# A change to a kernel

A Trainium2 kernel in Tile for eight cores. Each change is traced through the code before it is run; then its result is given, and at the end why.

## The inputs

From the reference program:

~~~python
D_MODEL = 4096
BATCH = 1
SEQ = 256
DEPTH = 1
CHUNK = 64
WINDOW = 128
WIN_CHUNKS = WINDOW // CHUNK
ATTN_HEAD_DIM = 128
ATTN_Q_HEADS = D_MODEL // 256
ATTN_KV_HEADS = ATTN_Q_HEADS // 4
ATTN_WIDTH = ATTN_Q_HEADS * ATTN_HEAD_DIM
KV_WIDTH = ATTN_KV_HEADS * ATTN_HEAD_DIM
HGRN_HEADS = D_MODEL // 256
HGRN_EXPAND = 128
HGRN_HEAD_V = 128
HGRN_WIDTH = HGRN_HEADS * HGRN_EXPAND
HGRN_V_WIDTH = HGRN_HEADS * HGRN_HEAD_V
SPLITS = (ATTN_WIDTH, KV_WIDTH, KV_WIDTH, ATTN_WIDTH,
          HGRN_WIDTH, HGRN_WIDTH, HGRN_V_WIDTH, HGRN_V_WIDTH,
          D_MODEL, D_MODEL)
N_IN = int(sum(SPLITS))
SPLIT_POINTS = tuple(int(p) for p in np.cumsum(SPLITS)[:-1])
EPS = 1e-6
kernel_name = "hybrid_swa_sink_hgrn2_gated_merge"
_drawn_inputs = setup_float32
def setup_float32(seed: int = 0) -> dict:
    key = jax.random.key(0)
    ks = jax.random.split(key, 10)
    f32 = jnp.float32
    x = jax.random.normal(ks[0], (BATCH, SEQ, D_MODEL), f32)
    norm_gain = 1.0 + 0.02 * jax.random.normal(ks[1], (DEPTH, D_MODEL), f32)
    w_in = jax.random.normal(ks[2], (DEPTH, D_MODEL, N_IN), f32) * D_MODEL ** -0.5
    attn_sinks = 0.5 * jax.random.normal(ks[3], (DEPTH, ATTN_Q_HEADS), f32)
    lb_logits = jax.random.normal(ks[4], (DEPTH + 1, HGRN_WIDTH), f32)
    hgrn_norm_gain = 1.0 + 0.02 * jax.random.normal(ks[5], (DEPTH, HGRN_V_WIDTH), f32)
    w_up_attn = jax.random.normal(ks[6], (DEPTH, ATTN_WIDTH, D_MODEL), f32) * ATTN_WIDTH ** -0.5
    w_up_hgrn = jax.random.normal(ks[7], (DEPTH, HGRN_V_WIDTH, D_MODEL), f32) * HGRN_V_WIDTH ** -0.5
    w_out = jax.random.normal(ks[8], (DEPTH, D_MODEL, D_MODEL), f32) * D_MODEL ** -0.5
    final_norm_gain = 1.0 + 0.02 * jax.random.normal(ks[9], (D_MODEL,), f32)
    return {"x": x, "norm_gain": norm_gain, "w_in": w_in, "attn_sinks": attn_sinks,
            "lb_logits": lb_logits, "hgrn_norm_gain": hgrn_norm_gain,
            "w_up_attn": w_up_attn, "w_up_hgrn": w_up_hgrn, "w_out": w_out,
            "final_norm_gain": final_norm_gain}
def setup_float32(seed=0):
    import zlib
    import numpy as np
    out = dict(_drawn_inputs(seed))
    spreads = {}
    factors = {'norm_gain': 5.871, 'attn_sinks': 8.0, 'hgrn_norm_gain': 8.0, 'final_norm_gain': 2.81}
    for name, (base, spread) in spreads.items():
        noise = np.random.default_rng([zlib.crc32(name.encode()), seed]).standard_normal(out[name].shape)
        drawn = base * np.exp(spread * noise) if base else spread * noise
        out[name] = __import__('jax').numpy.asarray(drawn.astype(out[name].dtype))
    for name, factor in factors.items():
        out[name] = (out[name] * factor).astype(out[name].dtype)
    return out
def setup_inputs():
    return {k: jnp.asarray(v).astype(jnp.bfloat16) for k, v in setup_float32(0).items()}
~~~

## The kernel

This version passes the check below.

~~~python
import numpy as np
import concourse.bass as bass
from concourse import mybir
from concourse.masks import make_identity
from concourse.libnrt import PhysicalAddress, get_dma_mask_from_physical, logical_to_physical_core_id
BF = mybir.dt.bfloat16
F32 = mybir.dt.float32
U8 = mybir.dt.uint8
ALU = mybir.AluOpType
ACT = mybir.ActivationFunctionType
AX = mybir.AxisListType
C8 = ("core_a", "core_b", "hbm")
EPS = 1e-6
SCALE = 128 ** -0.5
LEVELS = [64, 32, 16, 8, 4, 2, 1]
def input_shard_spec():
    return {
        "attn_sinks": (None, C8),
        "lb_logits": (None, C8),
        "hgrn_norm_gain": (None, C8),
        "w_up_attn": (None, None, C8),
        "w_up_hgrn": (None, None, C8),
    }
def _level_masks():
    s = np.arange(128)[:, None]
    t = np.arange(128)[None, :]
    m = np.zeros((128, len(LEVELS) + 2, 64), np.uint8)
    for i, h in enumerate(LEVELS):
        right = (np.arange(128) // h) % 2 == 1
        m[:, i] = ((s // (2 * h) == t // (2 * h)) & ((s // h) % 2 == 0))[:, right]
    m[:, len(LEVELS):] = np.eye(128, dtype=np.uint8).reshape(128, 2, 64)
    return m
def kernel(tc, ins, outs):
    nc = tc.nc
    ET = mybir.EngineType
    SP, VE, SE, TE, PL = ET.SP, ET.DVE, ET.Activation, ET.PE, ET.Pool
    V, S, P, PE, SY = nc.vector, nc.scalar, nc.gpsimd, nc.tensor, nc.sync
    x = ins["x"][0]
    w_in = ins["w_in"][0]
    out = outs[0][0]
    pid = SY.partition_id()
    pidv = V.partition_id()
    masks_d = nc.inline_tensor(_level_masks(), name="masks_d")
    G8 = [list(range(8))]
    with (
        tc.sbuf_pool(name="cst", bufs=1) as c,
        tc.sbuf_pool(name="strm", bufs=6) as strm,
        tc.sbuf_pool(name="tmp", bufs=2) as tmp,
        tc.psum_pool(name="pj", bufs=3) as pj,
        tc.psum_pool(name="sm", bufs=3) as smp,
        tc.psum_pool(name="po", bufs=2) as po,
    ):
        ev_kv = c.tile([128, 8, 256], BF, name="ev_kv")
        ev_a = c.tile([128, 8, 512], BF, tag="ev_a", name="ev_a")
        ev_b = c.tile([128, 8, 512], BF, tag="ev_b", name="ev_b")
        ev_y = [c.tile([128, 8, 256], BF, name=f"ev_y{j}") for j in range(4)]
        ev_o = [c.tile([128, 8, n + 2], BF, name=f"ev_o{t}") for t, n in enumerate((512, 262, 262))]
        shared = [ev_kv[:], ev_a[:], ev_b[:]] + [e[:] for e in ev_y] + [e[:] for e in ev_o]
        ones_b = c.tile([128, 128], BF, name="ones_b")
        V.memset(ones_b[:], 1.0)
        prm = c.tile([32, 128], BF, name="prm")
        prm2 = c.tile([6, 128], BF, name="prm2")
        identb = c.tile([128, 128], BF, name="identb")
        xr = c.tile([128, 2, 4096], BF, tag="xr", name="xr")
        xv = x.rearrange("(t p) d -> p t d", p=128)
        make_identity(nc, identb[:])
        wf = [strm.tile([128, 16, 256], BF, tag="w", name=f"wf{i}") for i in range(2)]
        wqb = [strm.tile([128, 16, 256], BF, tag="w", name=f"wqb{i}") for i in range(2)]
        def xload(eng, i):
            eng.dma_start(out=xr[:, :, 512 * i:512 * i + 512], in_=xv[:, :, 512 * i:512 * i + 512])
        def head_load(w, col, k, n):
            SY.dma_start(out=w[k // 16][:, k % 16:k % 16 + n, :], in_=w_in[128 * k:128 * k + 128 * n, bass.ds(pid * 256 + col, 256)].rearrange("(k p) n -> p k n", p=128))
        with tc.manual_schedule(engines={SP, SE}):
            S.dma_start(out=prm[:], in_=ins["norm_gain"][0].rearrange("(k p) -> k p", p=128))
            xload(SY, 0)
            xload(SY, 1)
            xload(S, 2)
            for i in range(8):
                head_load(wf, 7168, 4 * i, 4)
                if i < 7:
                    head_load(wqb, 5120, 4 * i, 4)
                if i < 5:
                    xload(SY, i + 3)
            head_load(wqb, 5120, 28, 2)
            head_load(wqb, 5120, 30, 2)
            S.dma_start(out=prm2[0:4, :], in_=ins["lb_logits"][:, :].rearrange("l (h p) -> (l h) p", p=128))
            S.dma_start(out=prm2[4:6, :], in_=ins["hgrn_norm_gain"][0].rearrange("(h p) -> h p", p=128))
        xres = c.tile([128, 2, 256], BF, name="xres")
        def wload_in(col, ncols, k0, nk, name, parts=1):
            t = strm.tile([128, nk, ncols], BF, tag="w", name=name)
            n = nk // parts
            for i in range(parts):
                k1 = k0 + n * i
                SY.dma_start(out=t[:, n * i:n * i + n, :], in_=w_in[128 * k1:128 * (k1 + n), bass.ds(col, ncols)].rearrange("(k p) n -> p k n", p=128))
            return t
        ones_f = c.tile([128, 128], F32, name="ones_f")
        P.memset(ones_f[:], 1.0)
        epsc = c.tile([128, 2], F32, name="epsc")
        P.memset(epsc[:, 0:1], EPS)
        P.memset(epsc[:, 1:2], 128 * EPS)
        warm = c.tile([128, 2], F32, name="warm")
        S.activation(warm[:], epsc[:], ACT.Sqrt)
        AT = c.tile([128, 4, 128], BF, name="AT")
        P.memset(AT[:], 0.0)
        vmix = c.tile([128, 2, 128], BF, name="vmix")
        P.memset(vmix[:], 0.0)
        masks = c.tile([128, len(LEVELS) + 2, 64], U8, name="masks")
        sinkb = c.tile([128, 2], BF, name="sinkb")
        gainT = c.tile([128, 32], F32, name="gainT")
        ssq = c.tile([128, 2, 4], F32, name="ssq")
        xT = c.tile([128, 32, 256], BF, tag="xT", name="xT")
        fps = [po.tile([128, 256], F32, tag="o", name=f"fps{h}") for h in range(2)]
        def load_gain():
            prm_ps = smp.tile([128, 32], BF, tag="s", name="prm_ps")
            PE.transpose(prm_ps[:], prm[:], identb[0:32, 0:32])
            V.tensor_copy(gainT[:], prm_ps[:])
        prmT = c.tile([128, 6], F32, name="prmT")
        def load_prm2():
            prm2_ps = smp.tile([128, 6], BF, tag="s", name="prm2_ps")
            PE.transpose(prm2_ps[:], prm2[:], identb[0:6, 0:6])
            V.tensor_copy(prmT[:], prm2_ps[:])
        def xt_group(g):
            for half in range(2):
                pt = smp.tile([128, 2, 256], BF, tag="s", name=f"xT_ps{half}")
                k = 4 * g + 2 * half
                for kk in range(2):
                    for t in range(2):
                        PE.transpose(pt[:, kk, 128 * t:128 * t + 128], xr[:, t, 128 * (k + kk):128 * (k + kk) + 128], identb[:])
                for kk in range(2):
                    V.tensor_scalar(xT[:, k + kk, :], pt[:, kk, :], gainT[:, k + kk:k + kk + 1], None, ALU.mult)
            if g % 2:
                for t in range(2):
                    jk = tmp.tile([128, 1024], BF, tag="jk", name="jk", bufs=1)
                    S.activation(jk[:], xr[:, t, 512 * (g - 1):512 * g + 512], ACT.Square, accum_out=ssq[:, t, g // 2:g // 2 + 1])
        qps = [pj.tile([128, 256], F32, tag="p", name=f"qps{h}") for h in range(2)]
        def fq_group(g):
            for w, pss in ((wf, fps), (wqb, qps)):
                for h in range(2):
                    for k in range(4 * g, 4 * g + 4):
                        PE.matmul(pss[h][:], w[k // 16][:, k % 16, 128 * h:128 * h + 128], xT[:, k, :], start=k == 0, stop=k == 31)
        with tc.manual_schedule(engines={TE, VE, SE}):
            warm_ps = smp.tile([128, 128], F32, tag="s", name="warm_ps")
            def warm_up(n):
                for i in range(n):
                    PE.matmul(warm_ps[:], ones_b[:], ones_b[:], start=True, stop=True)
            warm_up(22)
            load_gain()
            for g in range(9):
                if g < 8:
                    xt_group(g)
                if g == 3:
                    load_prm2()
                if g >= 1:
                    fq_group(g - 1)
            ss = c.tile([128, 2], F32, name="ss")
            V.tensor_reduce(ss[:], ssq[:], AX.X, ALU.add)
            rs = c.tile([128, 2], F32, name="rs")
            S.activation(rs[:], ss[:], ACT.Sqrt, bias=epsc[:, 0:1], scale=1.0 / 4096)
            V.reciprocal(rs[:], rs[:])
            dg = c.tile([128, 2, 2, 128], BF, name="dg")
            for t in range(2):
                V.tensor_scalar(dg[:, 0, t, :], identb[:], rs[:, t:t + 1], None, ALU.mult)
                V.scalar_tensor_tensor(dg[:, 1, t, :], identb[:], rs[:, t:t + 1], dg[:, 0, t, :], ALU.mult, ALU.subtract)
            hg = c.tile([128, 2], F32, name="hg")
            V.tensor_scalar(hg[:], prmT[:, 4:6], 128.0 ** 0.5, None, ALU.mult)
            lb = c.tile([128, 2], F32, name="lb")
            V.tensor_tensor(lb[:], prmT[:, 2:4], prmT[:, 0:2], ALU.subtract)
            S.activation(lb[:], lb[:], ACT.Exp)
            V.tensor_scalar(lb[:], lb[:], 1.0, None, ALU.add)
            V.reciprocal(lb[:], lb[:])
            V.tensor_scalar(lb[:], lb[:], 2.0 ** -63, None, ALU.max)
            lc1 = c.tile([128, 2], F32, name="lc1")
            V.tensor_scalar(lc1[:], lb[:], -0.5, 0.5, ALU.mult, ALU.add)
            lc2 = c.tile([128, 2], F32, name="lc2")
            V.tensor_tensor(lc2[:], lb[:], lc1[:], ALU.add)
        RB = c.tile([128, 256], F32, name="RB")
        RBh = c.tile([128, 256], F32, name="RBh")
        def make_rb():
            rb_ps = smp.tile([128, 256], F32, tag="s", name="rb_ps")
            for i in range(2):
                PE.matmul(rb_ps[:], ones_b[:], dg[:, i, :, :].rearrange("p t n -> p (t n)"), start=i == 0, stop=i == 1)
            V.tensor_scalar(RBh[:], rb_ps[:], 0.5, None, ALU.mult)
            V.tensor_copy(RB[:], rb_ps[:])
        def proj_w(w0, w1, col, hooks={}):
            ps = pj.tile([128, 256], F32, tag="p", name="pj_ps")
            for k in range(32):
                if k in hooks:
                    hooks[k]()
                wt, kk = (w0, k) if w1 is None else ((w0, k) if k < 16 else (w1, k - 16))
                PE.matmul(ps[:], wt[:, kk, col:col + 128], xT[:, k, :], start=k == 0, stop=k == 31)
            return ps
        def wpair(col, name, parts=1):
            return [wload_in(col, 256, 0, 16, name + "0", parts), wload_in(col, 256, 16, 16, name + "1", parts)]
        with tc.collective(replica_groups=G8, shared_outs=shared, sems=12) as cc:
            def bcast(dst, src, i):
                n = cc.remote_dma_broadcast_einops(dst, src, remote_sem=cc.sems[i], repeat="R p f -> S p R f")
                cc.wait_inc(cc.sems[i], n, acquire=[dst])
            fg = tmp.tile([128, 2, 256], F32, tag="f2", name="fg", bufs=4)
            kb = c.tile([128, 2, 256], BF, name="kb")
            def f_evac():
                make_rb()
                ft = tmp.tile([128, 2, 256], F32, tag="f2", name="ft", bufs=4)
                for h in range(2):
                    V.tensor_tensor(ft[:, h, :], fps[h][:], RBh[:], ALU.mult)
                    S.activation(ft[:, h, :], ft[:, h, :], ACT.Tanh)
                    V.tensor_scalar(fg[:, h, :], ft[:, h, :], lc1[:, h:h + 1], lc2[:, h:h + 1], ALU.mult, ALU.add)
                    V.tensor_scalar(kb[:, h, :], fg[:, h, :], -1.0, 1.0, ALU.mult, ALU.add)
            def silu_evac(ps, z, r, h):
                V.tensor_tensor(z[:, h, :], ps[:], RBh[:], ALU.mult)
                th = tmp.tile([128, 256], F32, tag="th", name="th")
                S.activation(th[:], z[:, h, :], ACT.Tanh)
                V.scalar_tensor_tensor(r[:, h, :], th[:], 1.0, z[:, h, :], ALU.add, ALU.mult)
            def silu(col, name, dt, parts=1, hooks=({}, {})):
                w = wpair(col, "w" + name, parts)
                r = c.tile([128, 2, 256], dt, name="r" + name)
                z = tmp.tile([128, 2, 256], F32, tag="f2", name="z" + name, bufs=4)
                for h in range(2):
                    silu_evac(proj_w(w[0], w[1], 128 * h, hooks[h]), z, r, h)
                return r
            with tc.manual_schedule(engines={TE}):
                f_evac()
                qb = c.tile([128, 2, 256], BF, name="rqb")
                zq = tmp.tile([128, 2, 256], F32, tag="f2", name="zqb", bufs=4)
                for h in range(2):
                    silu_evac(qps[h], zq, qb, h)
                gl = tmp.tile([128, 2, 256], F32, tag="f2", name="gl", bufs=4)
                S.activation(gl[:], fg[:], ACT.Ln)
                Gc = c.tile([128, 2, 256], F32, name="Gc")
                for h in range(2):
                    V.tensor_tensor_scan(Gc[:, h, :], ones_f[:, 0:1].to_broadcast([128, 256]), gl[:, h, :], 0.0, ALU.mult, ALU.add)
                w = wpair(pid * 256 + 9216, "wi", 2)
                Vh = c.tile([128, 2, 256], BF, name="Vh")
                for t in range(2):
                    ps = pj.tile([128, 256], F32, tag="p", name="pj_ps")
                    for k in range(32):
                        PE.matmul(ps[:], xT[:, k, 128 * t:128 * t + 128], w[k // 16][:, k % 16, :], start=k == 0, stop=k == 31)
                    V.tensor_scalar(Vh[:, t, :], ps[:], rs[:, t:t + 1], None, ALU.mult)
                Gf = Gc[:].rearrange("p h t -> p (h t)")
                kf_ = kb[:].rearrange("p h t -> p (h t)")
                qf_ = qb[:].rearrange("p h t -> p (h t)")
                AXc = c.tile([128, 2, 128], BF, name="AXc")
                osq = c.tile([128, 2, 256], BF, name="osq")
                oun = c.tile([128, 2, 256], F32, name="oun")
                def level(li):
                    h = ([128] + LEVELS + [0])[li]
                    if h:
                        nb = 512 // (2 * h)
                        Gv = Gf.rearrange("p (b u) -> p b u", u=2 * h)
                        D = tmp.tile([128, nb, 2 * h], F32, tag="D", name="D")
                        V.tensor_tensor(D[:], Gv, Gv[:, :, h - 1:h].to_broadcast([128, nb, 2 * h]), ALU.subtract)
                        E = tmp.tile([128, nb, 2 * h], BF, tag="E", name="E")
                        S.activation(E[:, :, h:], D[:, :, h:], ACT.Exp)
                        S.activation(E[:, :, :h], D[:, :, :h], ACT.Exp, scale=-1.0)
                        T = tmp.tile([128, nb, 2 * h], BF, tag="T", name="T", bufs=3)
                        V.tensor_tensor(T[:, :, h:], E[:, :, h:], qf_.rearrange("p (b u) -> p b u", u=2 * h)[:, :, h:], ALU.mult)
                        V.tensor_tensor(T[:, :, :h], E[:, :, :h], kf_.rearrange("p (b u) -> p b u", u=2 * h)[:, :, :h], ALU.mult)
                        L = R = T[:].rearrange("p b u -> p (b u)")
                    else:
                        L, R = kf_, qf_
                    if h == 128:
                        aps = smp.tile([128, 2, 128], F32, tag="s", name="ax_ps")
                        for hd in range(2):
                            PE.matmul(aps[:, hd, :], L[:, 256 * hd:256 * hd + 128], R[:, 256 * hd + 128:256 * hd + 256], start=True, stop=True)
                        V.tensor_copy(AXc[:], aps[:])
                    elif h:
                        nbi = 64 // h
                        aps = smp.tile([128, 4, nbi, h], F32, tag="s", name="al_ps")
                        for i in range(4):
                            PE.matmul(aps[:, i], L[:, 128 * i:128 * i + 128], T[:, nbi * i:nbi * i + nbi, h:], start=True, stop=True)
                        mk = masks[:, li - 1, :].rearrange("p (b u) -> p b u", u=h).unsqueeze(1).to_broadcast([128, 4, nbi, h])
                        V.copy_predicated(AT[:].rearrange("p i (b u) -> p i b u", u=2 * h)[:, :, :, h:], mk, aps[:])
                    else:
                        aps = smp.tile([128, 4, 128], F32, tag="s", name="al_ps")
                        for i in range(4):
                            PE.matmul(aps[:, i, :], L[:, 128 * i:128 * i + 128], R[:, 128 * i:128 * i + 128], start=True, stop=True)
                        mk = masks[:, len(LEVELS):, :].rearrange("p a b -> p (a b)").unsqueeze(1).to_broadcast([128, 4, 128])
                        V.copy_predicated(AT[:], mk, aps[:])
                def h_out():
                    o_ps = smp.tile([128, 2, 256], F32, tag="s", name="o_ps")
                    for hd in range(2):
                        hs = slice(128 * hd, 128 * hd + 128)
                        PE.matmul(o_ps[:, hd, 0:128], Vh[:, 0, hs], AT[:, 2 * hd, :], start=True, stop=True)
                        PE.matmul(o_ps[:, hd, 128:256], Vh[:, 1, hs], AT[:, 2 * hd + 1, :], start=True, stop=False)
                        PE.matmul(o_ps[:, hd, 128:256], Vh[:, 0, hs], AXc[:, hd, :], start=False, stop=True)
                    S.activation(osq[:], o_ps[:], ACT.Square)
                    V.tensor_copy(oun[:], o_ps[:])
                def h_norm():
                    n_ps = smp.tile([128, 512], F32, tag="s", name="n_ps")
                    PE.matmul(n_ps[:], ones_b[:], osq[:].rearrange("p h t -> p (h t)"), start=True, stop=True)
                    rn = tmp.tile([128, 2, 256], F32, tag="f2", name="rn", bufs=4)
                    S.activation(rn[:].rearrange("p h t -> p (h t)"), n_ps[:], ACT.Ln, bias=epsc[:, 1:2])
                    S.activation(rn[:], rn[:], ACT.Exp, scale=-0.5)
                    V.tensor_tensor(oun[:], oun[:], rn[:], ALU.mult)
                wkv = wload_in(pid % 2 * 512 + pid // 2 * 128 + 2048, 128, 0, 32, "wkv")
                SY.dma_start(out=masks[:], in_=masks_d[:, :, :])
                SY.dma_start(out=sinkb[:], in_=ins["attn_sinks"][:, :].to_broadcast([128, 2]))
                kvm = c.tile([128, 256], BF, name="kvm")
                ps = proj_w(wkv, None, 0, {16: lambda: level(0), 24: lambda: level(1)})
                V.tensor_tensor(kvm[:], ps[:], RB[:], ALU.mult)
                bcast(ev_kv[:], kvm[:], 0)
                w = wpair(pid * 256, "wq")
                qa = c.tile([128, 2, 256], BF, name="qa")
                for h in range(2):
                    ps = proj_w(w[0], w[1], 128 * h, {k: (lambda l=2 + 4 * h + n: level(l)) for n, k in enumerate((2, 10, 18, 26) if h == 0 else (4, 14, 24))})
                    V.tensor_tensor(qa[:, h, :], ps[:], RB[:], ALU.mult)
                vt = c.tile([128, 2, 128], BF, name="vt")
                prb = c.tile([128, 4, 128], BF, name="prb")
                pT = c.tile([128, 4, 128], BF, name="pT")
                oa = c.tile([128, 2, 256], F32, name="oa")
                def att1():
                    kv = c.tile([128, 2, 256], BF, name="kv")
                    V.tensor_copy(kv[:], ev_kv[:, bass.ds(pidv // 2 * 2, 2), :])
                    v_ps = smp.tile([128, 2, 128], BF, tag="s", name="v_ps")
                    for t in range(2):
                        PE.transpose(v_ps[:, t, :], kv[:, 1, 128 * t:128 * t + 128], identb[:])
                    V.tensor_copy(vt[:], v_ps[:])
                    V.tensor_copy(vmix[0:64, :, :], v_ps[0:64, :, :])
                    V.tensor_copy(vmix[64:128, 1, :], v_ps[64:128, 0, :])
                    s_ps = smp.tile([128, 4, 128], F32, tag="s", name="s_ps")
                    for hd in range(2):
                        for t in range(2):
                            PE.matmul(s_ps[:, 2 * hd + t, :], qa[:, hd, 128 * t:128 * t + 128], kv[:, 0, 128 * t:128 * t + 128], start=True, stop=True)
                    for hd in range(2):
                        PE.matmul(s_ps[0:64, 2 * hd + 1, 64:128], qa[:, hd, 128:192], kv[:, 0, 64:128], start=True, stop=True)
                    for hd in range(2):
                        V.memset(s_ps[0:64, 2 * hd, 64:128], -1e30)
                    mx = c.tile([128, 4], F32, name="mx")
                    V.tensor_reduce(mx[:], s_ps[:], AX.X, ALU.max)
                    sk = sinkb[:].unsqueeze(2).to_broadcast([128, 2, 2])
                    nm = c.tile([128, 4], F32, name="nm")
                    V.scalar_tensor_tensor(nm[:].rearrange("p (h t) -> p h t", h=2), mx[:].rearrange("p (h t) -> p h t", h=2), SCALE, sk, ALU.mult, ALU.max)
                    V.tensor_scalar(nm[:], nm[:], -1.0, None, ALU.mult)
                    pr = tmp.tile([128, 4, 128], F32, tag="f2", name="pr", bufs=4)
                    den = c.tile([128, 4], F32, name="den")
                    for i in range(4):
                        S.activation(pr[:, i, :], s_ps[:, i, :], ACT.Exp, bias=nm[:, i:i + 1], scale=SCALE, accum_out=den[:, i:i + 1])
                    es = c.tile([128, 4], F32, name="es")
                    V.tensor_tensor(es[:].rearrange("p (h t) -> p h t", h=2), sk, nm[:].rearrange("p (h t) -> p h t", h=2), ALU.add)
                    S.activation(es[:], es[:], ACT.Exp)
                    V.tensor_tensor(den[:], den[:], es[:], ALU.add)
                    V.reciprocal(den[:], den[:])
                    V.tensor_tensor(prb[:], pr[:], den[:].unsqueeze(2).to_broadcast([128, 4, 128]), ALU.mult)
                def att2():
                    pT_ps = smp.tile([128, 4, 128], BF, tag="s", name="pT_ps")
                    for i in range(4):
                        PE.transpose(pT_ps[:, i, :], prb[:, i, :], identb[:])
                    V.tensor_copy(pT[:], pT_ps[:])
                def att3():
                    oa_ps = smp.tile([128, 2, 256], F32, tag="s", name="oa_ps")
                    for hd in range(2):
                        for t in range(2):
                            PE.matmul(oa_ps[:, hd, 128 * t:128 * t + 64], vmix[:, t, :], pT[:, 2 * hd + t, 0:64], start=True, stop=True)
                            PE.matmul(oa_ps[:, hd, 128 * t + 64:128 * t + 128], vt[:, t, :], pT[:, 2 * hd + t, 64:128], start=True, stop=True)
                    V.tensor_copy(oa[:], oa_ps[:])
                za = silu(pid * 256 + 3072, "za", F32, 1, ({2: h_out, 22: h_norm}, {}))
                zb = silu(pid * 256 + 11264, "zb", F32, 1, ({2: att1}, {16: att2}))
                aT = c.tile([128, 512], BF, name="aT")
                def attn_done():
                    att3()
                    V.tensor_tensor(aT[:].rearrange("p (h t) -> p h t", h=2), oa[:], za[:], ALU.mult)
                    bcast(ev_a[:], aT[:], 1)
                bT = c.tile([128, 512], BF, name="bT")
                for hd in range(2):
                    V.scalar_tensor_tensor(bT[:, 256 * hd:256 * hd + 256], zb[:, hd, :], hg[:, hd:hd + 1], oun[:, hd, :], ALU.mult, ALU.mult)
                bcast(ev_b[:], bT[:], 2)
                tg = [c.tile([128, 4, 256], F32, name=f"tg{i}") for i in range(2)]
                for i, base in enumerate((13312, 17408)):
                    for q in range(2):
                        w = wpair(pid * 512 + (base + 256 * q), f"wg{i}{q}")
                        for h in range(2):
                            ps = proj_w(w[0], w[1], 128 * h, {6: attn_done} if i + q + h == 0 else {})
                            V.tensor_tensor(tg[i][:, 2 * q + h, :], ps[:], RBh[:], ALU.mult)
                            S.activation(tg[i][:, 2 * q + h, :], tg[i][:, 2 * q + h, :], ACT.Tanh)
            def mycols(ap):
                return ap.rearrange("p (h n) -> p h n", h=2)[:, :, bass.ds(pid * 256, 256)]
            fgain = c.tile([128, 2, 256], BF, name="fgain")
            SY.dma_start(out=fgain[:], in_=mycols(ins["final_norm_gain"][:].unsqueeze(0)).to_broadcast([128, 2, 256]))
            SY.dma_start(out=xres[:], in_=mycols(xv[:, 0, :]))
            xr2 = c.tile([128, 2, 256], BF, name="xr2")
            fgh = c.tile([128, 256], BF, name="fgh")
            for h in range(2):
                SY.dma_start(out=xr2[64 * h:64 * h + 64, :, :], in_=x[128:256, bass.ds(pid * 256 + 2048 * h, 256)].rearrange("(i t) n -> t i n", i=2))
                V.tensor_scalar(fgh[64 * h:64 * h + 64, :], fgain[64 * h:64 * h + 64, h, :], 0.5, None, ALU.mult)
            V.tensor_scalar(xr2[:], xr2[:], 2.0, None, ALU.mult)
            pair = c.tile([128, 128], BF, name="pair")
            for h in range(2):
                V.tensor_tensor(pair[:, 64 * h:64 * h + 64], identb[:, 0:64], identb[:, 64:128], ALU.add)
            wup = []
            wua = c.tile([128, 2, 8, 512], BF, tag="xr", name="wua")
            for i, nme in enumerate(("w_up_attn", "w_up_hgrn")):
                for q in range(2):
                    t = wua[:, q] if i == 0 else strm.tile([128, 8, 512], BF, tag="w", name=f"wup{i}{q}")
                    SY.dma_start(out=t if i == 0 else t[:], in_=ins[nme][0][1024 * q:1024 * q + 1024, :].rearrange("(k p) n -> p k n", p=128))
                    wup.append(t)
            wo = []
            wov = ins["w_out"][0].rearrange("(r j p) (h n) -> j p r h n", j=4, p=128, h=2)
            wob = c.tile([128, 2, 8, 512], BF, tag="xT", name="wob")
            for j in range(4):
                t = wob[:, j - 2] if j >= 2 else strm.tile([128, 8, 512], BF, tag="w", name=f"wo{j}")
                for h in range(2):
                    SY.dma_start(out=(t if j >= 2 else t[:])[:, :, 256 * h:256 * h + 256], in_=wov[j][:, :, h, bass.ds(pid * 256, 256)])
                wo.append(t)
            for j in range(4):
                pab = []
                for i, ev in enumerate((ev_a, ev_b)):
                    ps = pj.tile([128, 256], F32, tag="p", name="up_ps")
                    for k in range(16):
                        PE.matmul(ps[:], wup[2 * i + k // 8][:, k % 8, 128 * j:128 * j + 128], ev[:, k // 2, 256 * (k % 2):256 * (k % 2) + 256], start=k == 0, stop=k == 15)
                    pab.append(ps)
                t1 = tmp.tile([128, 256], F32, tag="t1", name="t1")
                V.scalar_tensor_tensor(t1[:], tg[0][:, j, :], 1.0, pab[0][:], ALU.add, ALU.mult)
                t2 = tmp.tile([128, 256], F32, tag="t2", name="t2")
                V.scalar_tensor_tensor(t2[:], tg[1][:, j, :], 1.0, pab[1][:], ALU.add, ALU.mult)
                ym = c.tile([128, 256], BF, name=f"ym{j}")
                V.tensor_tensor(ym[:], t1[:], t2[:], ALU.add)
                bcast(ev_y[j][:], ym[:], 3 + j)
            S.activation(warm[:], tg[1][:, 3, 0:2], ACT.Sqrt, bias=epsc[:, 0:1], scale=0.0)
            def to_rank0(*sends):
                for arm in tc.SwitchCoreId([PL]):
                    me = arm.logical % 8
                    first = arm.logical - me
                    phys = [logical_to_physical_core_id(first + r, arm.node_id_4) for r in range(8)]
                    routes = [get_dma_mask_from_physical(p, phys[0]) for p in phys]
                    root = PhysicalAddress.from_phys(phys[0], node_id=arm.node_id_4)
                    for dst, i, c0, c1 in sends:
                        if me:
                            P.memset(dst[:, 1:, c0:c1], 0.0)
                    for dst, i, c0, c1 in sends:
                        if me:
                            cc.remote_dma(dst[:, me, c0:c1], dst[:, 0, c0:c1], remote_sem=cc.sems[i], pid=root.pnc, routing_id=root.rid, dma_engine_mask=routes[me])
                        else:
                            cc.wait_inc(cc.sems[i], sum(bin(m).count("1") for m in routes[1:]), acquire=[dst[:, 1:, c0:c1]])
            for t in (1, 2):
                P.memset(ev_o[t][:, 0, 0:4], 0.0)
                P.memset(ev_o[t][:, 0, 260:264], 0.0)
            st = c.tile([128, 3], F32, name="st")
            ops = {}
            def out_part(i, c0, cn, js):
                if i not in ops:
                    ops[i] = po.tile([128, cn], F32, tag="o", name=f"out_ps{i}")
                for j in js:
                    for r in range(8):
                        PE.matmul(ops[i][:], ev_y[j][:, r, 0:128], wo[j][:, r, c0:c0 + cn], start=j == 0 and r == 0, stop=j == 3 and r == 7)
            def out_full(i):
                c0 = 256 * i
                xn = c.tile([128, 256], F32, name=f"xn{i}")
                V.scalar_tensor_tensor(xn[:], ops[i][:], 0.5, xres[:, i, :], ALU.mult, ALU.add)
                jk = tmp.tile([128, 256], BF, tag="jk", name="jk3", bufs=1)
                with nc.allow_low_precision(reason="the sum is kept in fp32 and rounded once when it is written"):
                    S.activation(jk[:], xn[:], ACT.Square, accum_out=ev_o[0][:, 0, 512 + i:513 + i])
                V.tensor_tensor(ev_o[0][:, 0, c0:c0 + 256], xn[:], fgain[:, i, :], ALU.mult)
                to_rank0((ev_o[0], 7 + i, c0, c0 + 256 + 2 * i))
            def out_half(i, t, c0, cn):
                ps = po.tile([128, cn], F32, tag="o", name=f"out_ps{i}")
                fused = i == 4
                if fused:
                    for h in range(2):
                        PE.matmul(ps[64 * h:64 * h + 64, :], identb[:, 64 * h:64 * h + 64], xr2[:, t - 1, c0:c0 + cn], start=True, stop=False)
                for j in range(4):
                    for r in range(8):
                        for h in range(2):
                            PE.matmul(ps[64 * h:64 * h + 64, :], ev_y[j][:, r, 64 + 64 * t:128 + 64 * t], wo[j][:, r, 256 * h + c0:256 * h + c0 + cn], start=not fused and j == 0 and r == 0, stop=j == 3 and r == 7)
                src = ps
                if not fused:
                    src = c.tile([128, cn], F32, name=f"xn{i}")
                    V.tensor_tensor(src[:], ps[:], xr2[:, t - 1, c0:c0 + cn], ALU.add)
                q = 260 if c0 else 3
                jk = tmp.tile([128, cn], BF, tag="jk", name="jk3", bufs=1)
                with nc.allow_low_precision(reason="the sum is kept in fp32 and rounded once when it is written"):
                    S.activation(jk[:], src[:], ACT.Square, scale=0.5, accum_out=ev_o[t][:, 0, q:q + 1])
                V.tensor_tensor(ev_o[t][:, 0, 4 + c0:4 + c0 + cn], src[:], fgh[:, c0:c0 + cn], ALU.mult)
                return ev_o[t], 7 + i, 4 + c0 if c0 else 0, 264 if c0 else 4 + cn
            def rstd(t, src):
                S.activation(st[:, t:t + 1], src, ACT.Sqrt, bias=epsc[:, 0:1], scale=1.0 / 4096)
                V.reciprocal(st[:, t:t + 1], st[:, t:t + 1])
            def finish0():
                V.tensor_reduce(st[:, 0:1], ev_o[0][:, :, 512:514], AX.XY, ALU.add)
                rstd(0, st[:, 0:1])
                ob = c.tile([128, 2, 8, 256], BF, tag="ev_a", name="ob0")
                for h in range(2):
                    V.tensor_scalar(ob[:, h, :, :], ev_o[0][:, :, 256 * h:256 * h + 256], st[:, 0:1], None, ALU.mult)
                    (S if h else SY).dma_start(out=out[0:128, 2048 * h:2048 * h + 2048], in_=ob[:, h, :, :].rearrange("p r n -> p (r n)"))
            tots = {}
            def total(t, q, start, stop):
                if start:
                    tots[t] = smp.tile([128, 1], F32, tag="s", name=f"tot{t}")
                for r in range(8):
                    PE.matmul(tots[t][:], pair[:], ev_o[t][:, r, q:q + 1], start=start and r == 0, stop=stop and r == 7)
            def finish(t):
                rstd(t, tots[t][:])
                ob = c.tile([128, 8, 256], BF, tag=f"tg{t - 1}", name=f"ob{t}")
                dst = out[64 + 64 * t:128 + 64 * t, :].rearrange("t (h n) -> h t n", h=2)
                for eng, r0, r1 in ((SY, 0, 4), (SY if t == 1 else S, 4, 8)):
                    V.tensor_scalar(ob[:, r0:r1, :], ev_o[t][:, r0:r1, 4:260], st[:, t:t + 1], None, ALU.mult)
                    eng.dma_start(out=dst[:, :, 256 * r0:256 * r1], in_=ob[:, r0:r1, :].rearrange("p r n -> p (r n)"))
            with tc.manual_schedule(engines={TE, VE, SE, SP}):
                out_part(0, 0, 256, (0, 1, 2))
                out_part(1, 256, 256, (0,))
                out_part(0, 0, 256, (3,))
                out_full(0)
                out_part(1, 256, 256, (1, 2, 3))
                out_full(1)
                finish0()
                to_rank0(out_half(2, 1, 0, 256))
                to_rank0(out_half(3, 2, 0, 192), out_half(4, 2, 192, 64))
                total(1, 3, True, True)
                finish(1)
                total(2, 3, True, False)
                total(2, 260, False, True)
                finish(2)
~~~

## The check

Each version is built for the chip and then run in the instruction-level simulator with its race detector on. The run must end, and the outputs must be finite and agree with the reference within bounds. A version can fail by a data race, a semaphore race, a deadlock, NaN or inf, wrong values, a read of memory that it has not written, or a refusal by the build. The simulator fills memory that was never written with NaN and refuses most reads of bytes that still belong to an earlier tile. Tile gives a tile its slot at its first write; tiles of one tag take their slots in the order in which the code first writes them, while other ready work may be reordered; a deadlock over slots is found when the kernel is built. The race detector takes semaphore waits and drains, with what follows from them, as order. Queue order serves between TensorE's matmuls and transposes, except in the row-tile case below; on another engine it does not order a compute instruction's write after an earlier compute instruction's read, whatever the distance. It also counts as data races, when nothing orders them, two engines on one PSUM bank and 32-partition quadrant, reads included; two matmuls from different row tiles of one tiling mode into one bank and quadrant; and two Pool instructions in which different Q7 cores both read or both write the same 16 partitions, the cores being counted from each operand's start partition. A wait on an engine's compute instruction covers its earlier compute instructions. Most reads of SBUF or PSUM bytes last written under another tensor's name are refused, padding included.

## Change 1, to the kernel above

~~~diff
--- before.py
+++ after.py
@@ -61,26 +61,25 @@
         prm = c.tile([32, 128], BF, name="prm")
         prm2 = c.tile([6, 128], BF, name="prm2")
         identb = c.tile([128, 128], BF, name="identb")
-        xr = c.tile([128, 2, 4096], BF, tag="xr", name="xr")
+        xTr = c.tile([128, 32, 256], BF, tag="xr", name="xTr")
         xv = x.rearrange("(t p) d -> p t d", p=128)
         make_identity(nc, identb[:])
         wf = [strm.tile([128, 16, 256], BF, tag="w", name=f"wf{i}") for i in range(2)]
         wqb = [strm.tile([128, 16, 256], BF, tag="w", name=f"wqb{i}") for i in range(2)]
-        def xload(eng, i):
-            eng.dma_start(out=xr[:, :, 512 * i:512 * i + 512], in_=xv[:, :, 512 * i:512 * i + 512])
+        def xload(i):
+            SY.dma_start_transpose(out=xTr[:, 4 * i:4 * i + 4, :], in_=x[:, 512 * i:512 * i + 512])
         def head_load(w, col, k, n):
             SY.dma_start(out=w[k // 16][:, k % 16:k % 16 + n, :], in_=w_in[128 * k:128 * k + 128 * n, bass.ds(pid * 256 + col, 256)].rearrange("(k p) n -> p k n", p=128))
         with tc.manual_schedule(engines={SP, SE}):
             S.dma_start(out=prm[:], in_=ins["norm_gain"][0].rearrange("(k p) -> k p", p=128))
-            xload(SY, 0)
-            xload(SY, 1)
-            xload(S, 2)
+            xload(0)
+            xload(1)
             for i in range(8):
                 head_load(wf, 7168, 4 * i, 4)
                 if i < 7:
                     head_load(wqb, 5120, 4 * i, 4)
-                if i < 5:
-                    xload(SY, i + 3)
+                if i < 6:
+                    xload(i + 2)
             head_load(wqb, 5120, 28, 2)
             head_load(wqb, 5120, 30, 2)
             S.dma_start(out=prm2[0:4, :], in_=ins["lb_logits"][:, :].rearrange("l (h p) -> (l h) p", p=128))
@@ -107,7 +106,7 @@
         masks = c.tile([128, len(LEVELS) + 2, 64], U8, name="masks")
         sinkb = c.tile([128, 2], BF, name="sinkb")
         gainT = c.tile([128, 32], F32, name="gainT")
-        ssq = c.tile([128, 2, 4], F32, name="ssq")
+        acc = c.tile([128, 256], F32, name="acc")
         xT = c.tile([128, 32, 256], BF, tag="xT", name="xT")
         fps = [po.tile([128, 256], F32, tag="o", name=f"fps{h}") for h in range(2)]
         def load_gain():
@@ -119,19 +118,19 @@
             prm2_ps = smp.tile([128, 6], BF, tag="s", name="prm2_ps")
             PE.transpose(prm2_ps[:], prm2[:], identb[0:6, 0:6])
             V.tensor_copy(prmT[:], prm2_ps[:])
-        def xt_group(g):
-            for half in range(2):
-                pt = smp.tile([128, 2, 256], BF, tag="s", name=f"xT_ps{half}")
-                k = 4 * g + 2 * half
-                for kk in range(2):
-                    for t in range(2):
-                        PE.transpose(pt[:, kk, 128 * t:128 * t + 128], xr[:, t, 128 * (k + kk):128 * (k + kk) + 128], identb[:])
-                for kk in range(2):
-                    V.tensor_scalar(xT[:, k + kk, :], pt[:, kk, :], gainT[:, k + kk:k + kk + 1], None, ALU.mult)
-            if g % 2:
-                for t in range(2):
-                    jk = tmp.tile([128, 1024], BF, tag="jk", name="jk", bufs=1)
-                    S.activation(jk[:], xr[:, t, 512 * (g - 1):512 * g + 512], ACT.Square, accum_out=ssq[:, t, g // 2:g // 2 + 1])
+        def x_group(g):
+            k = 4 * g
+            for kk in range(k, k + 4):
+                V.tensor_scalar(xT[:, kk, :], xTr[:, kk, :], gainT[:, kk:kk + 1], None, ALU.mult)
+            sq = tmp.tile([128, 4, 256], BF, tag="sq", name="sq")
+            S.activation(sq[:], xTr[:, k:k + 4, :], ACT.Square)
+            s2 = tmp.tile([128, 2, 256], F32, tag="f2", name="s2", bufs=4)
+            V.tensor_tensor(s2[:], sq[:, 0:2, :], sq[:, 2:4, :], ALU.add)
+            if g == 0:
+                V.tensor_tensor(acc[:], s2[:, 0, :], s2[:, 1, :], ALU.add)
+            else:
+                for i in range(2):
+                    V.tensor_tensor(acc[:], acc[:], s2[:, i, :], ALU.add)
         qps = [pj.tile([128, 256], F32, tag="p", name=f"qps{h}") for h in range(2)]
         def fq_group(g):
             for w, pss in ((wf, fps), (wqb, qps)):
@@ -143,19 +142,22 @@
             def warm_up(n):
                 for i in range(n):
                     PE.matmul(warm_ps[:], ones_b[:], ones_b[:], start=True, stop=True)
-            warm_up(22)
+            warm_up(20)
             load_gain()
+            warm_up(20)
+            ss_ps = smp.tile([128, 2], F32, tag="s", name="ss_ps")
             for g in range(9):
                 if g < 8:
-                    xt_group(g)
+                    x_group(g)
                 if g == 3:
                     load_prm2()
                 if g >= 1:
+                    if g == 8:
+                        for t in range(2):
+                            PE.matmul(ss_ps[:, t:t + 1], acc[:, 128 * t:128 * t + 128], ones_f[:, 0:1], start=True, stop=True)
                     fq_group(g - 1)
-            ss = c.tile([128, 2], F32, name="ss")
-            V.tensor_reduce(ss[:], ssq[:], AX.X, ALU.add)
             rs = c.tile([128, 2], F32, name="rs")
-            S.activation(rs[:], ss[:], ACT.Sqrt, bias=epsc[:, 0:1], scale=1.0 / 4096)
+            S.activation(rs[:], ss_ps[:], ACT.Sqrt, bias=epsc[:, 0:1], scale=1.0 / 4096)
             V.reciprocal(rs[:], rs[:])
             dg = c.tile([128, 2, 2, 128], BF, name="dg")
             for t in range(2):
@@ -291,18 +293,18 @@
                     S.activation(rn[:].rearrange("p h t -> p (h t)"), n_ps[:], ACT.Ln, bias=epsc[:, 1:2])
                     S.activation(rn[:], rn[:], ACT.Exp, scale=-0.5)
                     V.tensor_tensor(oun[:], oun[:], rn[:], ALU.mult)
+                w = wpair(pid * 256, "wq")
+                qa = c.tile([128, 2, 256], BF, name="qa")
+                for h in range(2):
+                    ps = proj_w(w[0], w[1], 128 * h, {k: (lambda l=3 * h + n: level(l)) for n, k in enumerate((8, 18, 28) if h == 0 else (6, 16, 26))})
+                    V.tensor_tensor(qa[:, h, :], ps[:], RB[:], ALU.mult)
                 wkv = wload_in(pid % 2 * 512 + pid // 2 * 128 + 2048, 128, 0, 32, "wkv")
                 SY.dma_start(out=masks[:], in_=masks_d[:, :, :])
                 SY.dma_start(out=sinkb[:], in_=ins["attn_sinks"][:, :].to_broadcast([128, 2]))
                 kvm = c.tile([128, 256], BF, name="kvm")
-                ps = proj_w(wkv, None, 0, {16: lambda: level(0), 24: lambda: level(1)})
+                ps = proj_w(wkv, None, 0, {4: lambda: level(6), 14: lambda: level(7), 24: lambda: level(8)})
                 V.tensor_tensor(kvm[:], ps[:], RB[:], ALU.mult)
                 bcast(ev_kv[:], kvm[:], 0)
-                w = wpair(pid * 256, "wq")
-                qa = c.tile([128, 2, 256], BF, name="qa")
-                for h in range(2):
-                    ps = proj_w(w[0], w[1], 128 * h, {k: (lambda l=2 + 4 * h + n: level(l)) for n, k in enumerate((2, 10, 18, 26) if h == 0 else (4, 14, 24))})
-                    V.tensor_tensor(qa[:, h, :], ps[:], RB[:], ALU.mult)
                 vt = c.tile([128, 2, 128], BF, name="vt")
                 prb = c.tile([128, 4, 128], BF, name="prb")
                 pT = c.tile([128, 4, 128], BF, name="pT")
~~~

### Trace

1. The diff in order.
   - `xr` becomes `xTr` [128, 32, 256] BF under tag "xr". `xload` becomes `SY.dma_start_transpose`, eight of them, all on SP.
   - `ssq` [128, 2, 4] becomes `acc` [128, 256] F32.
   - `xt_group` becomes `x_group`: no PE transposes, new tag "sq" (2 bufs), new tiles `s2` under "f2", and a sum in `acc`. The 1024-wide `jk` goes.
   - Warm-up becomes 20 + 20 matmuls around `load_gain`. `ss_ps` [128, 2] is added under "s", with two fp32 matmuls at g == 8; `ss` and its reduce go.
   - The q projection moves in front of the `wkv`, `masks` and `sinkb` loads. Levels 0 to 5 hang on it, levels 6 to 8 on the k/v projection.

2. Transposing loads. Trip i = 0 reads `x[:, 0:512]`, 256 rows by 512 columns, into `xTr[:, 0:4, :]`, which is 128 partitions by 4 by 256. Trip 3 fills blocks 12 to 15, trip 7 blocks 28 to 31. The loop issues `xload(0)`, `xload(1)`, then `xload(i + 2)` for i = 0 to 5, so all of 0 to 7 appear once. The dtype is 2-byte, the target is SBUF, the issuer is SP and the row count 256 is a multiple of 16, all within the Trainium skill's DMA-transpose constraints. Could two transposing streams corrupt each other? All eight come from SP, which is a single stream. The exact index order of a three-dimensional output is fixed by the builder and is not printed; block kk holding columns 128·kk onward is the reading that fits `gainT[:, kk:kk + 1]`.

3. Could the transposes overlap the remote writes of the collective? The first `bcast` sends `kvm`, which needs `RB`, which needs `dg`, `rs` and `ss_ps`, hence `acc` after group 7. All eight local transposes have therefore landed before this core sends. A faster peer could send earlier, but each peer needs its own whole chain first; Tile also serializes transposes against remote sends. Nothing here decides the check.

4. `x_group`. For g = 0, k = 0: four scalings write `xT[:, 0..3]`, the square writes `sq` [128, 4, 256], and `s2 = sq[0:2] + sq[2:4]`. Then `acc = s2[0] + s2[1]`, a first write, so no unwritten bytes are read. For g = 4, k = 16, `acc` gains two terms; g = 7 covers 28 to 31. Each `acc[p, t]` sums x² over 32 blocks. The squares are rounded to bf16, but the sum of 4096 of them averages that rounding. `s2` takes "f2" eight times with 4 bufs; each is freed by the vector adds that follow it. `fg`, `ft` and the rest come later under that tag. No cycle.

5. `ss_ps`. For t = 0 the matmul `acc[:, 0:128]` against `ones_f[:, 0:1]` gives [128, 1], the sum over partitions for token m; t = 1 writes column 1. Does the second `start=True` destroy the first result? The Trainium skill's PSUM page says such a matmul clears the bank's bits and not the data, and nothing accumulates afterwards. The operands are both fp32 in SBUF, and `ones_f` is written by `P.memset`. `S.activation(rs[:], ss_ps[:], ...)` reads PSUM from ScalarE, which is legal, and the scale 1/4096 makes the mean.

6. Slots of "s" (3). First writes run `warm_ps`, `prm_ps`, `prm2_ps` (g = 3), `ss_ps` (g = 8), `rb_ps`. `warm_ps` is last written by the second `warm_up(20)`, before `ss_ps` needs a slot as the fourth. `prm_ps` is freed by its copy. On PE the order is the code's order, and no wait points forward.

7. Space. Tiles of `cst` sum to about 133,140 bytes before the change, `strm` to 6 × 8192 = 49,152, and `tmp` to 25,600, with "f2" 8192, "th" 2048, "D" 4096, "E" 2048, "T" 3072, "jk" 2048, "t1" and "t2" 4096. That is 207,892 plus some small tiles. The change adds 4096 for "sq" and 1024 for `acc`, and takes 1536 off "jk" (now 512) and 40 for `ssq` and `ss`: 211,436. Against about 208 KiB, about 1,400 bytes remain. About twenty small tiles with padding to 32 bytes take some 640 more. It fits, narrowly.

8. Weight slots of "w" (6). `wf0`, `wf1`, `wqb0`, `wqb1`, `wi0`, `wi1` fill six. `wq0` and `wq1` now come next and take the first slots that f/q release, then `wkv`. PE uses them in the same order: `wi`, `wq`, `wkv`, `wza`. The moved order is consistent.

9. Levels on the q projection. `{k: (lambda l=3 * h + n: level(l)) ...}` gives levels 0, 1, 2 at k = 8, 18, 28 for h = 0, and 3, 4, 5 at 6, 16, 26 for h = 1. Levels 6, 7, 8 follow in the k/v projection, so all nine run, before `h_out`. `Gc`, `qb` and `kb` are produced ahead of these.

10. What else does a level read? For h = 128 (li = 0) only `AXc` is written, with no mask. For li = 1, h = 64, the code is `mk = masks[:, li - 1, :]...` and `V.copy_predicated(AT[:]..., mk, aps[:])`. So level 1 reads `masks[:, 0, :]`. Who writes it? `masks = c.tile(...)` only names it; no memset touches it, unlike `AT` and `vmix`. The only writer is `SY.dma_start(out=masks[:], in_=masks_d[:, :, :])`.

11. Where is that writer now? The call of `level(1)` is made inside `proj_w(w[0], w[1], 0, ...)` at k = 18, in the loop above `wkv = wload_in(...)`. The `masks` DMA stands below the loop. Before the change it stood above the first projection with hooks. Tile draws dependencies from code order, so the read at level 1 has no earlier write to wait for; the DMA is instead a later write that must follow the reads. Levels 1 to 5 therefore read masks rows 0 to 4 unwritten. Only levels 6 to 8 are traced after the load.

12. Could the DMA happen to run early and hide this? A write traced after reads is ordered behind them as write-after-read, so it cannot move ahead. `masks` also has no slot until its first write, so those readers find a tile without contents. Whether that is met as a refused read or in some other form in the builder is not printed; its substance is a read of memory nobody has written.

13. The other moved names. `sinkb` is read in `att1`, traced later in `zb`, after its load. `qa` is written before `att1`. `ev_kv` arrives by `bcast` before `att1`. These close.

14. Weighing. The masks read precedes its only write on every schedule, for five of the levels. The narrow space total is second and comes out under the limit. The transpose layout is third. The forecast is a failure by a read of never-written memory, at the first masked level.

Verdict before the run: it reads memory that it has not written, or goes out of bounds (chance of passing: 3 in 100).

### Result

The version read memory that it had not written, or went out of bounds.

~~~text
concourse.bass_interp.WorkerFailure: Worker process crashed during simulation: 1 (exit code 1), 2 (exit code 1), 3 (exit code 1), 4 (exit code 1), 5 (exit code 1), 6 (exit code 1), 7 (exit code 1), 8 (exit code 1)
Worker 1 raised RuntimeError: Attempt to read data for sbuf tensor masks_183 (id: 31) accessed memory that's uninitialized
(The other workers' errors are in this exception's `raised`, and on stderr.)
~~~

## Trying a fix

Steps 10 to 12 found it: the message's `masks_183`, "accessed memory that's uninitialized", is the tile `masks`, read by `level(1)` in the q projection before its only load. The load has to be traced above that projection; the moved order of projections can stay.

~~~diff
--- before.py
+++ after.py
@@ -294,4 +294,5 @@
                     S.activation(rn[:], rn[:], ACT.Exp, scale=-0.5)
                     V.tensor_tensor(oun[:], oun[:], rn[:], ALU.mult)
+                SY.dma_start(out=masks[:], in_=masks_d[:, :, :])
                 w = wpair(pid * 256, "wq")
                 qa = c.tile([128, 2, 256], BF, name="qa")
@@ -300,5 +301,4 @@
                     V.tensor_tensor(qa[:, h, :], ps[:], RB[:], ALU.mult)
                 wkv = wload_in(pid % 2 * 512 + pid // 2 * 128 + 2048, 128, 0, 32, "wkv")
-                SY.dma_start(out=masks[:], in_=masks_d[:, :, :])
                 SY.dma_start(out=sinkb[:], in_=ins["attn_sinks"][:, :].to_broadcast([128, 2]))
                 kvm = c.tile([128, 256], BF, name="kvm")
~~~

Every masked level, 1 to 8, is now traced after the load of `masks` and waits for it. The load depends on no weight slot, so it adds no cycle, and no tile or byte is added. What the first fault may have hidden is the index order of the transposed loads, the rounded squares in `acc`, or a race in the later exchange. The run already reached the levels, so the build and the space total hold, and a pass is likely. Chance of passing: 90 in 100.

The patched version passed the check.

The pass confirms that the masked levels now get their data, and that the transposed loads, the sum in `acc`, the space total and the later exchange meet the check; the patched version was not run on a chip. It cures the fault: the same load stands one projection earlier, with no other order added and no part of the change given up. `sinkb` needed no move, since `att1` reads it later.

## Why change 1 failed

The deciding rule: Tile derives dependencies from the order in which the code accesses a tile, so a load traced later waits for the earlier reads and cannot feed them. The refusal of unwritten bytes is the check's rule. Before the change the load stood above the first projection with hooks.

A chip would be harmed (not run): leftover bytes would choose which scores enter `AT`, which `h_out` multiplies with `Vh`.

The trace in hindsight. The forecast was right. Steps 10 and 11 decided it, and both hold.

The parts that step 7 names add up to its 211,436 bytes, but a count from the code gives 211,424 after the change for the tiles of 32 bytes or more, which leaves about 1,400. Its count of the small tiles is too high as well: fourteen tiles of `cst` are under 32 bytes, not about twenty. Padded, they take 448 bytes, so about 960 remain and the fit holds.

Step 2's block order was a reading of an unprinted builder rule. Step 3's peer argument does not order an incoming write against this core's transposes. Step 12 left open the form of the refusal: the simulator raised it, so the build accepted the program.

The patched version keeps the transposes, the sum in `acc`, the slots and the space, so its pass settles the doubts about layout and space for the build and the simulator only. It does not show whether a peer's write can meet this core's transposes on a chip.

To carry over. When a change moves calls that read a constant tile ahead of other code, check that the tile's load still precedes the first such call in code order; Tile orders a later load behind the earlier reads.
